# A change to a kernel

A Trainium2 kernel in Tile. Each change is traced through the code before it is run; then its result is given, and at the end why.

## The inputs

From the reference program:

~~~python
D_MODEL = 1024
BATCH = 1
SEQ = 512
DEPTH = 2
CHUNK = 64
N_META = 16
Q_BLOCK = 128
DIFF_HEADS = 4
DIFF_HEAD_DIM = 64
DIFF_V_DIM = 2 * DIFF_HEAD_DIM
FOX_HEADS = 8
FOX_HEAD_DIM = 64
DIFF_QK_W = DIFF_HEADS * 2 * DIFF_HEAD_DIM
DIFF_V_W = DIFF_HEADS * DIFF_V_DIM
FOX_W = FOX_HEADS * FOX_HEAD_DIM
EVEN_IN_W = 2 * DIFF_QK_W + DIFF_V_W + 3 * FOX_W + FOX_HEADS
EVEN_MIX_W = DIFF_V_W + FOX_W
RET_HEADS = 4
RET_QK_DIM = D_MODEL // RET_HEADS
RET_V_DIM = 2 * RET_QK_DIM
RET_QK_W = RET_HEADS * RET_QK_DIM
RET_V_W = RET_HEADS * RET_V_DIM
RET_IN_W = 2 * RET_QK_W + 2 * RET_V_W
D_FF = 4 * D_MODEL
N_EVEN = (DEPTH + 1) // 2
N_ODD = DEPTH // 2
DEEPNORM_ALPHA = (2 * DEPTH) ** 0.25
DEEPNORM_BETA = (8 * DEPTH) ** -0.25
LN_EPS = 1e-5
RMS_EPS = 1e-6
kernel_name = "hybrid_diff_fox_retention_deepnorm"
F32 = jnp.float32
_drawn_inputs = setup_inputs
def setup_inputs(seed: int = 0) -> dict:
    key = jax.random.key(seed)
    ks = jax.random.split(key, 13)
    def nrm(k, shape, scale):
        return jax.random.normal(k, shape, F32) * scale
    beta = DEEPNORM_BETA
    x = nrm(ks[0], (BATCH, SEQ, D_MODEL), 1.0)
    meta_tokens = nrm(ks[1], (N_META, D_MODEL), 1.0)
    even_col_scale = jnp.concatenate([
        jnp.ones((2 * DIFF_QK_W,), F32), jnp.full((DIFF_V_W,), beta, F32),
        jnp.ones((2 * FOX_W,), F32), jnp.full((FOX_W,), beta, F32),
        jnp.ones((FOX_HEADS,), F32)])
    even_w_in = nrm(ks[2], (N_EVEN, D_MODEL, EVEN_IN_W), D_MODEL ** -0.5) * even_col_scale
    even_f_bias = jnp.linspace(1.0, 6.0, FOX_HEADS, dtype=F32) + nrm(ks[3], (N_EVEN, FOX_HEADS), 0.1)
    diff_lambda = nrm(ks[4], (N_EVEN, 4, DIFF_HEAD_DIM), 0.1)
    diff_subln_g = 1.0 + nrm(ks[5], (N_EVEN, DIFF_V_DIM), 0.02)
    even_w_out = nrm(ks[6], (N_EVEN, EVEN_MIX_W, D_MODEL), EVEN_MIX_W ** -0.5 * beta)
    ret_col_scale = jnp.concatenate([
        jnp.ones((2 * RET_QK_W,), F32), jnp.full((RET_V_W,), beta, F32), jnp.ones((RET_V_W,), F32)])
    ret_w_in = nrm(ks[7], (N_ODD, D_MODEL, RET_IN_W), D_MODEL ** -0.5) * ret_col_scale
    ret_w_out = nrm(ks[8], (N_ODD, RET_V_W, D_MODEL), RET_V_W ** -0.5 * beta)
    ln_g = 1.0 + nrm(ks[9], (DEPTH, 2, D_MODEL), 0.02)
    ln_b = nrm(ks[10], (DEPTH, 2, D_MODEL), 0.02)
    ffn_w1 = nrm(ks[11], (DEPTH, D_MODEL, D_FF), D_MODEL ** -0.5 * beta)
    ffn_w2 = nrm(ks[12], (DEPTH, D_FF, D_MODEL), D_FF ** -0.5 * beta)
    return {"x": x, "meta_tokens": meta_tokens, "even_w_in": even_w_in, "even_f_bias": even_f_bias,
            "diff_lambda": diff_lambda, "diff_subln_g": diff_subln_g, "even_w_out": even_w_out,
            "ret_w_in": ret_w_in, "ret_w_out": ret_w_out, "ln_g": ln_g, "ln_b": ln_b,
            "ffn_w1": ffn_w1, "ffn_w2": ffn_w2}
def setup_inputs(seed=0):
    import zlib
    import numpy as np
    out = dict(_drawn_inputs(seed))
    spreads = {}
    factors = {'diff_lambda': 24.458, 'diff_subln_g': 8.0, 'even_f_bias': 3.433}
    for name, (base, spread) in spreads.items():
        noise = np.random.default_rng([zlib.crc32(name.encode()), seed]).standard_normal(out[name].shape)
        drawn = base * np.exp(spread * noise) if base else spread * noise
        out[name] = __import__('jax').numpy.asarray(drawn.astype(out[name].dtype))
    for name, factor in factors.items():
        out[name] = (out[name] * factor).astype(out[name].dtype)
    return out
~~~

## The kernel

This version passes the check below. Parts that the changes do not touch are left out, as marked.

~~~python
import math
from contextlib import ExitStack
import concourse.bass as bass
import concourse.tile as tile
from concourse import mybir
from concourse._compat import with_exitstack
F32 = mybir.dt.float32
F32R = mybir.dt.float32r
AF = mybir.ActivationFunctionType
ALU = mybir.AluOpType
AX = mybir.AxisListType
P = 128
D = 1024
KT = D // P
SEQ = 512
META = 16
L = SEQ + META
HALF = L // 2
STACK = 6 * META
PAIR = 36
CHUNK = 64
DIFF_HEADS = 4
FOX_HEADS = 8
RET_HEADS = 4
DFF = 4096
NG = 4
ALPHA = math.sqrt(2.0)
LAM_INIT = 0.8 - 0.6 * math.exp(0.0)
LN_EPS = 1e-5
RMS_EPS = 1e-6
BIG = 1.0e30
SQ_SCALE = 2.0 ** -40
N_STAG = 6
N_PRE = 3
LAST_SPLIT = 256
VAR_AT = 3
LAST_STEPS = (3, 4, 5, 6, 7)
LN_STEPS = (3, 5, 7)
WIDE = 3
SQ_AT = 0
POWER_AT = 1
NORM_AT = 2
GATE = mybir.DependencyInfo(mybir.DependencyClass.NoSync, mybir.DependencyReason.SCHED_ONLY)
def weight_plan():
    plan = []
    qa, ka, va, qb, kb, vb = (512 * i for i in range(6))
    def wide(name, c0):
        for kk in range(4):
            plan.append(("B", name, 0, 256 * kk, c0))
    def tall(name, c0, r0=0):
        plan.append(("A", name, 0, r0, c0))
    wide("even_w_in", va)
    for p in range(8):
        q0, k0 = (qa + P * p, ka + P * p) if p < 4 else (qb + P * (p - 4), kb + P * (p - 4))
        if p == 4:
            wide("even_w_in", vb)
        tall("even_w_in", q0)
        tall("even_w_in", k0)
    for f in range(KT):
        tall("even_w_out", P * f)
    def mlp(layer):
        def up(g, f):
            plan.append(("A", "ffn_w1", layer, 0, D * g + P * f))
        def down(g, f):
            plan.append(("A", "ffn_w2", layer, D * g, P * f))
        def quad(g, q):
            plan.append(("Q", "ffn_w1", layer, 0, D * g + 2 * P * q))
        for f in range(8):
            up(0, f)
        for g in range(NG):
            if g and g + 1 < NG:
                quad(g + 1, 0)
            for f in range(KT):
                down(g, f)
            if g + 1 < NG:
                for q in range(min(g, 1), 4):
                    quad(g + 1, q)
    mlp(0)
    def ret_qk(h):
        for base in (0, 1024):
            for t in range(2):
                tall("ret_w_in", base + 256 * h + P * t)
    ret_qk(0)
    for h in range(RET_HEADS):
        wide("ret_w_in", 2048 + 512 * h)
        for t in range(4):
            tall("ret_w_in", 4096 + 512 * h + P * t)
        if h + 1 < RET_HEADS:
            ret_qk(h + 1)
        if h % 2:
            for c in range(4):
                for g in (h - 1, h):
                    plan.append(("C", "ret_w_out", 0, 512 * g, 256 * c))
    mlp(1)
    return plan
def plan_tiles(plan):
    first, n = [], 0
    for item in plan:
        first.append(n)
        n += 2 if item[0] == "Q" else 1
    return first
@with_exitstack
def kernel_body(
    ctx: ExitStack,
    tc: tile.TileContext,
    x: bass.AP,
    w: bass.AP,
    wfb: bass.AP,
    fbias: bass.AP,
    lamv: bass.AP,
    subln: bass.AP,
    lnp: bass.AP,
    c_nb: bass.AP,
    c_fm: bass.AP,
    c_rd: bass.AP,
    c_rm: bass.AP,
    c_id: bass.AP,
    c_mb: bass.AP,
    c_sel: bass.AP,
    c_e4: bass.AP,
    out: bass.AP,
):
    nc = tc.nc
    act, dve = nc.scalar, nc.vector
    class Ordered:
        last = None
        on = False
        def put(self, ins):
            if self.on and self.last is not None:
                tc.add_manual_dep(ins.ins, self.last, GATE, reason="order")
            self.last = ins.ins.name
            return ins
        def matmul(self, *a, **k):
            return self.put(nc.tensor.matmul(*a, **k))
        def transpose(self, *a, **k):
            return self.put(nc.tensor.transpose(*a, **k))
    pe = Ordered()
    plan = weight_plan()
    first_tile = plan_tiles(plan)
    cpool = ctx.enter_context(tc.tile_pool(name="cpool", bufs=1))
    upool = ctx.enter_context(tc.tile_pool(name="upool", bufs=43))
    rpool = ctx.enter_context(tc.tile_pool(name="rpool", bufs=3))
    spool = ctx.enter_context(tc.tile_pool(name="spool", bufs=64))
    ps_mm = ctx.enter_context(tc.tile_pool(name="ps_mm", bufs=2, space=bass.MemoryType.PSUM))
    ps_s = ctx.enter_context(tc.tile_pool(name="ps_s", bufs=4, space=bass.MemoryType.PSUM))
    def both(dt=F32, name="u"):
        return upool.tile([P, 2, L], dt, tag="u", name=name)
    def two(dt=F32, name="u"):
        t = both(dt, name)
        return t[:, 0, :], t[:, 1, :]
    def flat(dt, name):
        return both(dt, name).rearrange("p a b -> p (a b)")[:, :1024]
    def raw_tile():
        return rpool.tile([P, 1024], F32, tag="raw", name="raw")
    def bank(name="bank"):
        return ps_s.tile([P, 512], F32, tag="s", name=name)
    def two_banks(name="mm"):
        return ps_mm.tile([P, 2, 512], F32, tag="mm", name=name)
    def small(shape, name="sm"):
        return spool.tile(shape, F32, tag="sm", name=name)
    def f(t):
        return t.bitcast(F32)
    def dup(t, n):
        return t.rearrange("p (o n) -> p o n", o=1).broadcast_to([P, 2, n])
    def use_log_exp(after=None):
        if after is None:
            act.preload_act_table_set("natural_log_exp_and_others")
        else:
            with tc.issue_after(after.ins):
                act.preload_act_table_set("natural_log_exp_and_others")
    queue = {"next": 0, "used": 0, "ready": []}
    def after(ins, before):
        tc.add_manual_dep(ins.ins, before.ins.name, GATE, reason="order")
    def prepare(load=nc.sync.dma_start):
        i = queue["next"]
        if i == len(plan):
            return
        queue["next"] += 1
        if plan[i][0] == "Q":
            quad = {}
            quad["steps"] = quad_steps(quad, first_tile[i])
            next(quad["steps"])
            queue["ready"].append(quad)
            return
        raw = raw_tile()
        load(out=raw, in_=w[first_tile[i]])
        if plan[i][1] == "even_w_in" and i > 5:
            queue["ready"].append(rounded(raw, w[first_tile[i]]))
        else:
            queue["ready"].append(halves(raw))
    def halves(raw):
        wh, wl = flat(F32R, "wh"), flat(F32R, "wl")
        act.copy(out=wh, in_=raw)
        dve.tensor_tensor(out=wl, in0=raw, in1=f(wh), op=ALU.subtract)
        return wh, wl
    def rounded(raw, source):
        wh, wl = flat(F32R, "wh"), flat(F32R, "wl")
        act.copy(out=wh, in_=raw)
        act.activation(out=wl, in_=f(wh), func=AF.Copy, scale=-1.0)
        nc.gpsimd.dma_start(out=wl, in_=source, accum_op=ALU.add)
        return wh, wl
    def quad_steps(quad, at):
        lo, hi = slice(0, 512), slice(512, 1024)
        r0, r1 = raw_tile(), raw_tile()
        nc.sync.dma_start(out=r0, in_=w[at])
        nc.sync.dma_start(out=r1, in_=w[at + 1])
        yield
        h, l = halves(r0)
        quad["11"], quad["22"] = (h[:, lo], l[:, lo]), (h[:, hi], l[:, hi])
        yield
        s0 = flat(F32, "sums")
        dve.tensor_tensor(out=s0.rearrange("p (a b) -> p a b", a=2), in0=r0.rearrange("p (a b) -> p a b", a=2),
                          in1=dup(r1[:, hi], 512), op=ALU.add)
        yield
        h, l = halves(s0)
        quad["c"], quad["a"] = (h[:, lo], l[:, lo]), (h[:, hi], l[:, hi])
        s1 = flat(F32, "sums")
        dve.tensor_tensor(out=s1[:, lo], in0=s0[:, hi], in1=r0[:, lo], op=ALU.add)
        yield
        dve.tensor_tensor(out=s1[:, hi], in0=s1[:, lo], in1=r1[:, lo], op=ALU.add)
        t = flat(F32R, "w12")
        act.copy(out=t[:, lo], in_=r1[:, lo])
        dve.tensor_tensor(out=t[:, hi], in0=r1[:, lo], in1=f(t)[:, lo], op=ALU.subtract)
        quad["12"] = t[:, lo], t[:, hi]
        yield
        h, l = halves(s1)
        quad["b"], quad["d"] = (h[:, lo], l[:, lo]), (h[:, hi], l[:, hi])
    def advance():
        for item in queue["ready"]:
            if isinstance(item, dict) and next(item["steps"], item) is not item:
                return
    def weights(kind, ahead=2):
        while queue["next"] < min(len(plan), queue["used"] + 1 + (1 if kind == "Q" else ahead)):
            prepare()
        assert plan[queue["used"]][0] == kind
        queue["used"] += 1
        if kind == "Q":
            quad = queue["ready"].pop(0)
            for _ in quad["steps"]:
                pass
            return quad
        wh, wl = queue["ready"].pop(0)
        k, n = {"A": (8, P), "B": (2, 512), "C": (4, 256)}[kind]
        return tuple(t.rearrange("p (k n) -> p k n", k=k, n=n) for t in (wh, wl))
    PASSES = ((0, 0), (0, 1), (1, 0))
    def product(outs, pairs, lo=0, hi=None):
        hi = len(pairs) if hi is None else hi
        for k in range(lo, hi):
            lhs, rhs = pairs[k]
            for i, (a, b) in enumerate(PASSES):
                for dst, sel in outs:
                    pe.matmul(dst, lhsT=lhs[a], rhs=sel(rhs[b]), start=k == 0 and i == 0,
                              stop=k == len(pairs) - 1 and i == 2)
    def cols(c0, n):
        return lambda t: t[:, c0:c0 + n]
    def stationary(wt, k):
        return [wt[0][:, k, :], wt[1][:, k, :]]
    def dense_parts(wt, xs, span):
        c0, n = span
        pairs = [[stationary(wt, k), xs[k]] for k in range(len(xs))]
        if n == L:
            ps = two_banks()
            outs = [(ps[:, 0, :HALF], cols(0, HALF)), (ps[:, 1, :HALF], cols(HALF, HALF))]
            return ps[:, :, :HALF], outs, pairs
        ps = bank()
        return ps[:, :n], [(ps[:, :n], cols(c0, n))], pairs
    def dense(wt, xs, span):
        ps, outs, pairs = dense_parts(wt, xs, span)
        product(outs, pairs)
        return ps
    def dense_steps(wt, xs, span, size, done):
        ps, outs, pairs = dense_parts(wt, xs, span)
        for lo in range(0, len(pairs), size):
            product(outs, pairs, lo, lo + size)
            if lo + size < len(pairs):
                yield
        done(ps)
    def run_all(steps):
        for _ in steps:
            pass
    def on(t, span):
        c0, n = span
        v = t[:, c0:c0 + n]
        if n == L:
            v = v.rearrange("p (a b) -> p a b", a=2)
        return v
    ident = cpool.tile([P, P], F32, name="ident")
    ones = cpool.tile([P, P], F32, name="ones")
    lnp_sb = cpool.tile([P, 4, 2, KT], F32, name="lnp_sb")
    sub_sb = cpool.tile([P, 1], F32, name="sub_sb")
    eps = cpool.tile([P, 1], F32, name="eps")
    lam = cpool.tile([P, 1], F32, name="lam")
    fb_sb = cpool.tile([FOX_HEADS, 1], F32, name="fb_sb")
    mb_sb = cpool.tile([META, 16, META], F32, name="mb_sb")
    sm_d = cpool.tile([META, 8, META], F32, name="sm_d")
    sm_f = cpool.tile([META, 8, META], F32, name="sm_f")
    e4_sb = cpool.tile([P, 4, PAIR], F32, name="e4_sb")
    wfb_sb = cpool.tile([P, KT, FOX_HEADS], F32, name="wfb_sb")
    wfb_h = cpool.tile([P, KT, FOX_HEADS], F32R, name="wfb_h")
    hm = cpool.tile([P, KT, STACK], F32R, name="hm")
    km = cpool.tile([P, 2, 2, STACK], F32R, name="km")
    wfb_l = cpool.tile([P, KT, FOX_HEADS], F32R, name="wfb_l")
    FULL = (0, L)
    use_log_exp()
    def split(src, dst=None, rows=slice(0, P), n=L):
        src = src[:, :n]
        h, l = dst or two(F32R, "s")
        act.copy(out=h[rows, :n], in_=src)
        dve.tensor_tensor(out=l[rows, :n], in0=src, in1=f(h)[rows, :n], op=ALU.subtract)
        return h, l
    def split_span(ps, span, scale=1.0, dst=None):
        h, l = dst or two(F32R, "s")
        act.activation(out=on(h, span), in_=ps, func=AF.Copy, scale=scale)
        if scale == 1.0:
            dve.tensor_tensor(out=on(l, span), in0=ps, in1=on(f(h), span), op=ALU.subtract)
        else:
            dve.scalar_tensor_tensor(out=on(l, span), in0=ps, scalar=scale, in1=on(f(h), span),
                                     op0=ALU.mult, op1=ALU.subtract)
        return h, l
    xs = []
    loads = {"last": None}
    def load(out, in_):
        dma = nc.sync.dma_start(out=out, in_=in_)
        if loads["last"] is not None:
            after(dma, loads["last"])
        loads["last"] = dma
        return dma
    prepare(load)
    for j in range(KT // 2):
        raw = both(F32, "xf")
        for i in range(2):
            load(raw[:, i, :], x[2 * j + i])
        for i in range(2):
            pair = both(F32R, "s")
            xs.append(split(raw[:, i, :], dst=(pair[:, 0, :], pair[:, 1, :])))
            act.copy(out=hm[:, 2 * j + i, :].rearrange("p (c a n) -> p a c n", c=3, a=2),
                     in_=f(pair)[:, :, :META].rearrange("p a (o n) -> p a o n", o=1).broadcast_to([P, 2, 3, META]))
# ... lines 338 to 361 left out
    def split_stack(src, low, n):
        t = two(F32R, "st")[0]
        act.copy(out=t[:STACK, :n], in_=src)
        rows = slice(32 * low, 32 * low + 32)
        dve.tensor_tensor(out=t[rows, :n], in0=src[rows, :], in1=f(t)[rows, :n], op=ALU.subtract)
        return t
    def value_part(ps, xs, k, t, w, n, i):
        if t == 4:
            pe.matmul(ps[:n, :], lhsT=hm[:, k, :n], rhs=w[i][:, k % 2, :], start=k == 0 and i == 0,
                      stop=k == KT - 1 and i == 1)
            return
        c0 = META + P * t
        a, b = PASSES[i]
        pe.matmul(ps, lhsT=xs[k][b][:, c0:c0 + P], rhs=w[a][:, k % 2, :], start=k == 0 and i == 0,
                  stop=k == KT - 1 and i == 2)
    def value_split(ps, t, n):
        if t < 4:
            return split(ps, n=512)
        return split_stack(ps[:n, :], 2, 512)
    def value_block(xs, wts, t, n=STACK):
        ps = bank("v_ps")
        for k in range(KT):
            for i in range(3 if t < 4 else 2):
                value_part(ps, xs, k, t, wts[k // 2], n, i)
        return value_split(ps, t, n)
    def value_streamed(xs):
        accs = [bank("v_ps") for _ in range(4)] + [two_banks("vm_ps")[:, 0, :]]
        for k in range(KT):
            if k % 2 == 0:
                wt = weights("B", ahead=3)
            order = [(t, i) for t in range(5) for i in range(3 if t < 4 else 2)]
            for t, i in order:
                value_part(accs[t], xs, k, t, wt, STACK, i)
        return [value_split(accs[t], t, STACK) for t in range(5)]
    va = value_streamed(xs)
    load_constants()
    def q_steps(size, into):
        return dense_steps(weights("A"), xs, FULL, size,
                           lambda ps: into.append(split_span(ps, FULL, scale=-0.125)))
    def k_steps(size, into):
        return dense_steps(weights("A"), xs, FULL, size, lambda ps: into.append(split_span(ps, FULL)))
    def lam_terms():
        prod = two(F32, "prod")[0][:, :64]
        dots = [small([P, 1], "dot") for _ in range(2)]
        for i in range(2):
            dve.tensor_tensor_reduce(out=prod, in0=lv_sb[:, 2 * i, :], in1=lv_sb[:, 2 * i + 1, :], scale=1.0,
                                     scalar=0.0, op0=ALU.mult, op1=ALU.add, accum_out=dots[i])
            act.activation(out=dots[i], in_=dots[i], func=AF.Exp)
        dve.scalar_tensor_tensor(out=lam, in0=dots[0], scalar=LAM_INIT, in1=dots[1], op0=ALU.add, op1=ALU.subtract)
    R8 = slice(0, FOX_HEADS)
    def forget_products():
        act.copy(out=wfb_h, in_=wfb_sb)
        dve.tensor_tensor(out=wfb_l, in0=wfb_sb, in1=f(wfb_h), op=ALU.subtract)
        ps = two_banks("fb_ps")
        product([(ps[R8, 0, :HALF], cols(0, HALF)), (ps[R8, 1, :HALF], cols(HALF, HALF))],
                [((wfb_h[:, k, :], wfb_l[:, k, :]), xs[k]) for k in range(KT)])
        z, e = two(F32, "fz")
        dve.tensor_scalar(out=on(z[R8], FULL), in0=ps[R8, :, :HALF], scalar1=fb_sb, scalar2=None, op0=ALU.add)
        return z, e
    def forget_sums(ze, into):
        z, e, t, r = (v[R8] for v in ze + two(F32, "ft"))
        dve.scalar_tensor_tensor(out=e, in0=z, scalar=-1.0, in1=z, op0=ALU.mult, op1=ALU.max)
        act.activation(out=e, in_=e, func=AF.Exp, scale=-1.0)
        yield
        dve.tensor_scalar(out=t, in0=e, scalar1=1.0, scalar2=None, op0=ALU.add)
        dve.tensor_scalar(out=r, in0=t, scalar1=-1.0, scalar2=None, op0=ALU.add)
        dve.tensor_tensor(out=e, in0=e, in1=r, op=ALU.subtract)
        yield
        act.activation(out=t, in_=t, func=AF.Ln)
        act.activation(out=r, in_=t, func=AF.Exp, scale=-1.0)
        dve.tensor_tensor(out=e, in0=e, in1=r, op=ALU.mult)
        yield
        dve.tensor_tensor(out=t, in0=t, in1=e, op=ALU.add)
        dve.scalar_tensor_tensor(out=z, in0=z, scalar=0.0, in1=t, op0=ALU.min, op1=ALU.subtract)
        yield
        dve.memset(r, 1.0)
        cum = two(F32, "cum")[0][R8]
        dve.tensor_tensor_scan(out=cum, data0=r, data1=z, initial=0.0, op0=ALU.mult, op1=ALU.add)
        base, stack = two(F32, "base")[0], two(F32R, "stack")[0]
        dve.memset(base[:64], 0.0)
        dve.memset(base[64:STACK], 1.0)
        act.copy(out=stack[:STACK], in_=base[:STACK])
        h, l = split(cum, rows=R8)
        yield
        act.copy(out=stack[R8], in_=f(h)[R8])
        act.copy(out=stack[32:32 + FOX_HEADS], in_=f(l)[R8])
        into.append(stack[:STACK])
    def forget_rows(srcs, table):
        selr = flat(F32R, "selr")[:STACK]
        act.copy(out=selr, in_=sel[:STACK])
        yield
        for g in range(4):
            sides = two(F32R, "rows")
            for side in range(2):
                ps = two_banks("rows_ps")
                m = 2 * g + side
                for b in range(2):
                    pe.matmul(ps[:, b, :HALF], lhsT=selr[:, P * m:P * m + P],
                              rhs=srcs[0][:, b * HALF:b * HALF + HALF], start=True, stop=True)
                act.copy(out=on(sides[side], FULL), in_=ps[:, :, :HALF])
                if side:
                    table.append(sides)
                yield
                if m == 1:
                    yield
    MAPS = [slice(64 * m, 64 * m + 64) for m in range(2)]
    def score_tiles(q, k, i, bias, fox, es):
        keys, c0 = META + P * (i + 1), META + P * i
        segs = [(0, keys)] if keys <= 512 else [(0, HALF), (HALF, HALF)]
        inits = [3.0e38, 3.0e38]
        pairs = [(q[a], k[b]) for a, b in PASSES] + ([fox] if fox is not None else [])
        for k0, n in segs:
            banks = [bank("s_ps") for _ in es]
            for j, (lhs, rhs) in enumerate(pairs):
                for ps, rows in zip(banks, MAPS):
                    pe.matmul(ps[:, :n], lhsT=lhs[rows, c0:c0 + P], rhs=rhs[rows, k0:k0 + n], start=j == 0,
                              stop=j == len(pairs) - 1)
            off = P * (3 - i) + k0
            for m, (ps, e) in enumerate(zip(banks, es)):
                low = small([P, 1], "low")
                dve.tensor_tensor_reduce(out=e[:, k0:k0 + n], in0=ps[:, :n], in1=bias[:, off:off + n], scale=1.0,
                                         scalar=inits[m], op0=ALU.add, op1=ALU.min, accum_out=low)
                inits[m] = low
        sums = []
        for e, low in zip(es, inits):
            sums.append(small([P, 1], "sum"))
            act.activation(out=e, in_=e, func=AF.Exp, bias=low, scale=-1.0, accum_out=sums[-1])
        return sums
    def key_tiles(tiles):
        return [tiles[0][:, :META + P], tiles[0][:, META + P:2 * META + 3 * P], tiles[1][:, :META + 3 * P], tiles[2]]
    def meta_scores(q, k, fox, slot, into):
        banks = [bank("sm_ps") for _ in MAPS]
        pairs = [(q[a], k[b]) for a, b in PASSES] + ([fox] if fox is not None else [])
        for j, (lhs, rhs) in enumerate(pairs):
            for ps, rows in zip(banks, MAPS):
                pe.matmul(ps[:META, :META], lhsT=lhs[rows, :META], rhs=rhs[rows, :META], start=j == 0,
                          stop=j == len(pairs) - 1)
        for m, ps in enumerate(banks):
            dve.tensor_tensor(out=into[:, (slot + m) % 8, :], in0=ps[:META, :META], in1=mb_sb[:, slot + m, :], op=ALU.add)
    def stacked(t, into, i):
        act.copy(out=into[:t.shape[0], STACK * i:STACK * i + STACK].rearrange("p (o n) -> p o n", n=META),
                 in_=t.rearrange("p (o n) -> p o n", o=1).broadcast_to([t.shape[0], STACK // META, META]))
    def turn(ps_list, copies, wide=True):
        banks = [[(0, i) for i in range(4)], [(1, 1), (1, 2), (1, 3), (3, 3)], [(2, 2), (2, 3)]]
        def flip(ps, blocks):
            for c, (j, i) in enumerate(blocks):
                pe.transpose(out=ps[:, P * c:P * c + P], in_=ps_list[i][:, META + P * j:META + P * j + P],
                             identity=ident)
        turned = []
        if wide:
            ps = two_banks("t_ps")
            h, l = (both(F32R, "turned")[:, :, :512] for _ in range(2))
            for b in range(2):
                flip(ps[:, b, :], banks[b])
            act.copy(out=h, in_=ps)
            dve.tensor_tensor(out=l, in0=ps, in1=f(h), op=ALU.subtract)
            turned = [(h[:, b, :], l[:, b, :]) for b in range(2)]
        for blocks in banks[len(turned):]:
            ps = bank("t_ps")
            flip(ps, blocks)
            turned.append(split(ps, n=P * len(blocks)))
        ps = bank("t_ps")
        for i in range(4):
            pe.transpose(out=ps[:STACK, P * i:P * i + P], in_=copies[:, STACK * i:STACK * i + STACK], identity=ident)
        turned.append(split_stack(ps[:STACK, :512], 1, 512))
        return turned
    def mix_values(turned, v, vc0, ps):
        spans = [(0, 0, P, 0, 512, 0), (1, 1, P, 0, 384, 128), (2, 2, P, 0, 256, 256), (1, 3, P, 384, 128, 384)]
        for s, (src, blk, rows, s0, n, o0) in enumerate(spans):
            for i, (a, b) in enumerate(PASSES):
                pe.matmul(ps[:, o0:o0 + n], lhsT=v[blk][a][:rows, vc0:vc0 + P], rhs=turned[src][b][:rows, s0:s0 + n],
                          start=s == 0 and i == 0, stop=False)
        pe.matmul(ps, lhsT=v[4][:STACK, vc0:vc0 + P], rhs=turned[3][:STACK, :512], start=False, stop=True)
    os_ = [None] * KT
    od_t = [both(F32, "od") for _ in range(2)]
    od = [od_t[h // 2][:, h % 2, :] for h in range(4)]
    def diff_scores(h, q, k, filler, previous):
        pools = [two(F32, "e") for _ in range(3)]
        maps = [key_tiles([t[m] for t in pools]) for m in range(2)]
        copies = two(F32, "copies")[0]
        sums = {}
        def finish(i):
            e0, e1 = maps[0][i], maps[1][i]
            r0, r1 = small([P, 1], "r"), small([P, 1], "r")
            dve.reciprocal(out=r1, in_=sums[i, 1])
            dve.tensor_tensor(out=r1, in0=r1, in1=lam, op=ALU.mult)
            act.activation(out=e1, in_=e1, func=AF.Copy, scale=r1)
            dve.reciprocal(out=r0, in_=sums[i, 0])
            dve.scalar_tensor_tensor(out=e0, in0=e0, scalar=r0, in1=e1, op0=ALU.mult, op1=ALU.subtract)
            stacked(e0[:, :META], copies, i)
        for i in range(4):
            sums[i, 0], sums[i, 1] = score_tiles(q, k, i, nb[h], None, [maps[m][i] for m in range(2)])
            if i:
                finish(i - 1)
            next(filler, None)
            if i == 1:
                previous()
        finish(3)
        return maps[0], copies
    def diff_meta_scores(h, q, k):
        meta_scores(q, k, None, 2 * h, sm_d)
    def diff_mix(h, turned):
        ps = bank("o_ps")
        mix_values(turned, va, P * h, ps)
        act.copy(out=od[h][:, META:], in_=ps)
    def meta_softmax(s, n):
        mn, sm, rs = (small([META, 8], nm)[:, :n] for nm in ("mmn", "msm", "mrs"))
        wide = lambda t: t.rearrange("p (a o) -> p a o", o=1).broadcast_to([META, n, META])
        dve.tensor_reduce(out=mn, in_=s, axis=AX.X, op=ALU.min)
        dve.tensor_tensor(out=s, in0=s, in1=wide(mn), op=ALU.subtract)
        act.activation(out=s, in_=s, func=AF.Exp, scale=-1.0)
        dve.tensor_reduce(out=sm, in_=s, axis=AX.X, op=ALU.add)
        dve.reciprocal(out=rs, in_=sm)
        dve.tensor_tensor(out=s, in0=s, in1=wide(rs), op=ALU.mult)
    def meta_turn(p, n):
        ps = bank("mt_ps")
        copies = two(F32, "copies")[0]
        for i in range(n):
            stacked(p[:, i, :], copies, i)
        for i in range(n):
            pe.transpose(out=ps[:STACK, META * i:META * i + META], in_=copies[:META, STACK * i:STACK * i + STACK],
                         identity=ident[:META, :META])
        return split_stack(ps[:STACK, :META * n], 1, META * n)
    def diff_meta_probs():
        meta_softmax(sm_d, 8)
        pairs = sm_d.rearrange("p (h m) k -> p h m k", m=2)
        dve.tensor_scalar(out=pairs[:, :, 1, :], in0=pairs[:, :, 1, :], scalar1=lam[:META], scalar2=None, op0=ALU.mult)
        pm = two(F32, "pm")[0][:META, :64].rearrange("p (a b) -> p a b", a=4)
        dve.tensor_tensor(out=pm, in0=pairs[:, :, 0, :], in1=pairs[:, :, 1, :], op=ALU.subtract)
        return pm
    def diff_meta_mix(pt):
        ps = bank("mo_ps")
        for h in range(4):
            pe.matmul(ps[:, META * h:META * h + META], lhsT=va[4][:STACK, P * h:P * h + P],
                      rhs=pt[:STACK, META * h:META * h + META], start=True, stop=True)
        for j in range(2):
            act.copy(out=od_t[j][:, :, :META],
                     in_=ps[:, 2 * META * j:2 * META * j + 2 * META].rearrange("p (a b) -> p a b", a=2))
    R4 = slice(0, PAIR)
    def diff_squares(sqs):
        sqs += [both(F32, "sq") for _ in range(2)]
        for sq, od in zip(sqs, od_t):
            dve.tensor_scalar(out=sq, in0=od, scalar1=2.0 ** 100, scalar2=-2.0 ** 100, op0=ALU.min, op1=ALU.max)
            act.activation(out=sq, in_=sq, func=AF.Square, scale=SQ_SCALE)
            yield
    def diff_power(sqs, into):
        ms = two_banks("ms_ps")
        for j, sq in enumerate(sqs):
            for i in range(2):
                h = 2 * j + i
                for b in range(2):
                    pe.matmul(ms[R4, b, :HALF], lhsT=e4_sb[:, h, :], rhs=sq[:, i, b * HALF:b * HALF + HALF],
                              start=h == 0, stop=h == 3)
        yield
        (m, k), (r, u), (v, _) = ((a[R4], b[R4]) for a, b in (two(F32, "m4"), two(F32, "r4"), two(F32, "v4")))
        dve.tensor_scalar(out=m.rearrange("p (a b) -> p a b", a=2), in0=ms[R4, :, :HALF], scalar1=2.0 ** 60,
                          scalar2=RMS_EPS * SQ_SCALE * SQ_SCALE, op0=ALU.min, op1=ALU.add)
        dve.tensor_scalar(out=k, in0=m, scalar1=2.0 ** -40, scalar2=2.0 ** 40 - 1.0, op0=ALU.is_lt, op1=ALU.mult)
        dve.scalar_tensor_tensor(out=u, in0=k, scalar=1.0, in1=m, op0=ALU.add, op1=ALU.mult)
        act.activation(out=r, in_=u, func=AF.Ln)
        yield
        act.activation(out=r, in_=r, func=AF.Exp, scale=-0.5)
        newton(r, u, v)
        dve.tensor_scalar(out=k, in0=k, scalar1=(2.0 ** 20 - 1.0) / (2.0 ** 40 - 1.0), scalar2=1.0, op0=ALU.mult,
                          op1=ALU.add)
        dve.tensor_tensor(out=r, in0=r, in1=k, op=ALU.mult)
        dve.tensor_scalar(out=k, in0=m, scalar1=2.0 ** 41, scalar2=None, op0=ALU.is_lt)
        dve.tensor_tensor(out=r, in0=r, in1=k, op=ALU.mult)
        dve.tensor_scalar(out=sub_sb, in0=sub_sb, scalar1=(1.0 - LAM_INIT) * SQ_SCALE, scalar2=None, op0=ALU.mult)
        t, b4 = two(F32R, "rh")
        b4 = b4[R4, :512].rearrange("p (a b) -> p a b", a=4)
        act.copy(out=b4, in_=b4_sb[R4])
        act.copy(out=t[R4], in_=r)
        low = slice(32, PAIR)
        dve.tensor_tensor(out=t[low], in0=r[low], in1=f(t)[low], op=ALU.subtract)
        into += [t[R4], b4]
    def diff_norm(r, b4):
        for h in range(4):
            bc = two_banks("bc_ps")
            for b in range(2):
                pe.matmul(bc[:, b, :HALF], lhsT=b4[:, h, :], rhs=r[:, b * HALF:b * HALF + HALF],
                          start=True, stop=True)
            dve.scalar_tensor_tensor(out=on(od[h], FULL), in0=on(od[h], FULL), scalar=sub_sb, in1=bc[:, :, :HALF],
                                     op0=ALU.mult, op1=ALU.mult)
            os_[h] = split(od[h])
            yield
            if h == 2:
                yield
    def newton(r, v, u):
        dve.tensor_tensor(out=u, in0=r, in1=r, op=ALU.mult)
        dve.tensor_tensor(out=u, in0=u, in1=v, op=ALU.mult)
        dve.tensor_scalar(out=u, in0=u, scalar1=-0.5, scalar2=1.5, op0=ALU.mult, op1=ALU.add)
        dve.tensor_tensor(out=r, in0=r, in1=u, op=ALU.mult)
    def fox_scores(pair, q, k, filler):
        pools = [two(F32, "e") for _ in range(3)]
        maps = [key_tiles([t[m] for t in pools]) for m in range(2)]
        copies = two(F32, "copies")
        sums = []
        def finish(i):
            for m in range(2):
                r = small([P, 1], "r")
                dve.reciprocal(out=r, in_=sums[i][m])
                dve.tensor_scalar(out=maps[m][i], in0=maps[m][i], scalar1=r, scalar2=None, op0=ALU.mult)
                stacked(maps[m][i][:, :META], copies[m], i)
        for i in range(4):
            sums.append(score_tiles(q, k, i, fm, fox_rows[pair], [t[i] for t in maps]))
            if i:
                finish(i - 1)
            next(filler, None)
        next(filler, None)
        next(filler, None)
        finish(3)
        meta_scores(q, k, fox_rows[pair], 8 + 2 * pair, sm_f)
        return list(zip(maps, copies))
    def fox_mix(h, turned):
        rows = slice(64 * (h % 2), 64 * (h % 2) + 64)
        if h % 2 == 0:
            os_[4 + h // 2] = two(F32R, "o")
        dh, dl = os_[4 + h // 2]
        ps = bank("o_ps")
        mix_values(turned, vb, P * (h // 2), ps)
        act.copy(out=dh[rows, META:], in_=ps[rows, :])
        dve.tensor_tensor(out=dl[rows, META:], in0=ps[rows, :], in1=f(dh)[rows, META:], op=ALU.subtract)
    def fox_meta_probs(h0, h1):
        p = sm_f[:, h0:h1, :]
        meta_softmax(p, h1 - h0)
        return p
    def fox_meta_mix(h0, h1, pt):
        ps = bank("mo_ps")
        for h in range(h0, h1):
            c = META * (h - h0)
            pe.matmul(ps[:, c:c + META], lhsT=vb[4][:STACK, P * (h // 2):P * (h // 2) + P],
                      rhs=pt[:STACK, c:c + META], start=True, stop=True)
        for h in range(h0, h1):
            rows = slice(64 * (h % 2), 64 * (h % 2) + 64)
            dh, dl = os_[4 + h // 2]
            src = ps[rows, META * (h - h0):META * (h - h0) + META]
            act.copy(out=dh[rows, :META], in_=src)
            dve.tensor_tensor(out=dl[rows, :META], in0=src, in1=f(dh)[rows, :META], op=ALU.subtract)
    got = []
    run_all(q_steps(8, got))
    run_all(k_steps(8, got))
    lam_terms()
    def qk_filler(into):
        yield from q_steps(2, into)
        yield
        yield from k_steps(2, into)
    def value_filler(bw, into):
        for t in range(4):
            into.append(value_block(xs, bw, t))
            yield
    def alternate(*steps):
        live = list(steps)
        while live:
            for part in list(live):
                if next(part, live) is live:
                    live.remove(part)
            yield
    def first_of(steps, n):
        for _ in range(n):
            next(steps, None)
            yield
    waiting = rows = None
    fox_rows, sums = [], []
    bw, vb = None, []
    pe.on = True
    for h in range(4):
        q, k = got
        got = []
        if h < 3:
            filler = qk_filler(got)
            if h == 0:
                next(filler)
            if h == 1:
                filler = alternate(filler, forget_sums(fb_ps, sums))
            if h == 2:
                rows = forget_rows(sums, fox_rows)
                filler = alternate(filler, first_of(rows, 7))
        else:
            bw = [weights("B") for _ in range(4)]
            filler = alternate(value_filler(bw, vb), rows)
        es = diff_scores(h, q, k, filler, lambda: waiting is None or diff_mix(h - 1, waiting))
        run_all(filler)
        if h == 0:
            fb_ps = forget_products()
        diff_meta_scores(h, q, k)
        if h == 2:
            sums = None
            for _ in range(2):
                prepare()
        waiting = turn(*es)
    fb_ps = None
    pm = diff_meta_probs()
    vb.append(value_block(xs, bw, 4))
    bw = None
    run_all(q_steps(8, got))
    pt = meta_turn(pm, 4)
    run_all(k_steps(8, got))
    diff_mix(3, waiting)
    waiting = None
    diff_meta_mix(pt)
    pm = pt = nb = None
    y_t = []
    early, sqs, r4 = [], [], []
    def some(parts):
        for lo in (0, 2, 4):
            product(parts[1], parts[2], lo, lo + 2)
            yield
    def chained(*steps):
        for part in steps:
            yield from part
            yield
    for pair in range(4):
        q, k = got
        got = []
        if pair < 3:
            filler = qk_filler(got)
        else:
            for j in range(KT // 2):
                t = both(F32, "y")
                for i in range(2):
                    nc.sync.dma_start(out=t[:, i, :], in_=x[2 * j + i])
                y_t.append(t)
            early += [dense_parts(weights("A"), os_[:6] + [None] * 2, FULL) for _ in range(2)]
            filler = chained(*[some(parts) for parts in early])
        if pair == SQ_AT:
            filler = alternate(filler, diff_squares(sqs))
        if pair == POWER_AT:
            filler = alternate(filler, diff_power(sqs, r4))
        if pair == NORM_AT:
            filler = alternate(filler, diff_norm(*r4))
        es = fox_scores(pair, q, k, filler)
        q = k = None
        if pair % 2:
            pm = fox_meta_probs(2 * pair - 2, 2 * pair + 2)
        turned = []
        for m in range(2):
            turned.append(turn(*es[m], pair < WIDE))
            es[m] = None
            next(filler, None)
        run_all(filler)
        if pair > 1:
            pt = meta_turn(pm, 4)
        for m in range(2):
            fox_mix(2 * pair + m, turned[m])
            turned[m] = None
        if pair > 1:
            fox_meta_mix(4 * pair - 8, 4 * pair - 4, pt)
        fox_rows[pair] = None
    q = k = got = sqs = r4 = fm = fox_rows = xs = None
    pm = pt = turned = es = filler = sel = lv_sb = b4_sb = None
    va = vb = None
    pe.on = False
    y = [y_t[k // 2][:, k % 2, :] for k in range(KT)]
    def rsqrt_of(ps, n, scale, eps_col):
        (r, v), (u, _) = ((a[:, :n], b[:, :n]) for a, b in (two(F32, "rs"), two(F32, "ru")))
        dve.tensor_scalar(out=v, in0=ps[:, :n], scalar1=scale, scalar2=(LN_EPS, RMS_EPS)[eps_col],
                          op0=ALU.mult, op1=ALU.add)
        act.activation(out=r, in_=v, func=AF.Ln)
        act.activation(out=r, in_=r, func=AF.Exp, scale=-0.5)
        newton(r, v, u)
        return r
    def sum_rows(acc, n):
        ps = bank("sum_ps")
        pe.matmul(ps[:, :n], lhsT=ones, rhs=acc[:, :n], start=True, stop=True)
        return ps
    def tile_sum(tiles, n):
        acc = tiles[0]
        for t in tiles[1:]:
            dve.tensor_tensor(out=acc, in0=acc, in1=t, op=ALU.add)
        dve.tensor_tensor(out=acc[:, 0, :], in0=acc[:, 0, :], in1=acc[:, 1, :], op=ALU.add)
        return acc[:, 0, :]
    def layer_norm(span, li, hs):
# ... lines 835 to 855 left out
        def exact(j):
# ... lines 857 to 865 left out
            dve.tensor_tensor(out=hl, in0=t, in1=f(hh), op=ALU.subtract)
            if li == 1 and c0 == 0:
                for i, v in enumerate((hh, hl)):
                    dst = hm[:, 2 * j:2 * j + 2, :].rearrange("p k (c a n) -> p k c a n", c=3, a=2)
# ... lines 870 to 881 left out
    def last_norm(span):
# ... lines 883 to 911 left out
        (m, mm), (r, v), (u, _) = ((a[:, :n], b[:, :n]) for a, b in (two(F32, "m"), two(F32, "rs"), two(F32, "ru")))
# ... lines 913 to 926 left out
        for j, t in enumerate(ts):
# ... lines 928 to 930 left out
            for i in range(2):
                k = 2 * j + i
                g, b = lnp_sb[:, 3, 0, k:k + 1], lnp_sb[:, 3, 1, k:k + 1]
                if i and j != 2:
                    lines.append(dve.tensor_scalar(out=t[:, i, :], in0=t[:, i, :], scalar1=g, scalar2=b,
                                                   op0=ALU.mult, op1=ALU.add))
# ... lines 937 to 939 left out
    def new_hidden():
        tiles = [(both(F32R, "hh"), both(F32R, "hl")) for _ in range(KT // 2)]
        return tiles, [(tiles[k // 2][0][:, k % 2, :], tiles[k // 2][1][:, k % 2, :]) for k in range(KT)]
    def step(norm, times=1):
        for _ in range(times):
            next(norm, None)
    def interleave(runs, norm):
        for i, run in enumerate(runs):
            run(i)
            if i in (0, 3):
                step(norm)
        step(norm)
# ... lines 952 to 956 left out
        held = [(get(), run) for get, run in jobs[n - skip:]]
# ... lines 958 to 964 left out
        def later(i):
            held[i][1](held[i][0], b)
            if i + N_PRE < len(held):
                prepare()
            if i + n in steps:
                step(second)
        interleave([later] * len(held), first)
        return second
    def early_highs(wt, xs, span, norm=None):
# ... lines 974 to 980 left out
        for at, (k, i) in enumerate(order):
            lhs, rhs = pairs[k]
            a, b = PASSES[i]
            for dst, sel in outs:
                pe.matmul(dst, lhsT=lhs[a], rhs=sel(rhs[b]), start=at == 0, stop=at == 3 * KT - 1)
            if norm is not None and at == 0:
                step(norm)
        return ps
    def begin(jobs, xs, a, b, norm):
        held = [(get(), put) for get, put in jobs]
        for i, (wt, put) in enumerate(held):
            put(early_highs(wt, xs, a, None if i else norm), a)
            if i == VAR_AT:
                step(norm)
        step(norm)
        for wt, put in held:
            put(early_highs(wt, xs, b), b)
            prepare()
    def add_into(y, scale):
        def put(ps, span):
            if scale is None:
                dve.tensor_tensor(out=on(y, span), in0=on(y, span), in1=ps, op=ALU.add)
            else:
                dve.scalar_tensor_tensor(out=on(y, span), in0=on(y, span), scalar=scale, in1=ps,
                                         op0=ALU.mult, op1=ALU.add)
        return put
    def job(xs, put, kind="A"):
        return (lambda: weights(kind), lambda wt, span: put(dense(wt, xs, span), span))
# ... lines 1009 to 1011 left out
    def squared(dst):
        def put(ps, span):
            r, s = two(F32, "relu")
            n = span[1]
            a = r[:, :n].rearrange("p (a b) -> p a b", a=2) if n == L else r[:, :n]
            act.activation(out=a, in_=ps, func=AF.Relu)
            gh, gl = (t[:, span[0]:span[0] + n] for t in dst)
            act.activation(out=gh, in_=r[:, :n], func=AF.Square)
            dve.tensor_tensor(out=s[:, :n], in0=r[:, :n], in1=r[:, :n], op=ALU.mult)
            dve.tensor_tensor(out=gl, in0=s[:, :n], in1=f(gh), op=ALU.subtract)
        return put
    def combined(a, b, into):
        (c1, n), (c2, _) = a, b
# ... lines 1025 to 1040 left out
    def quad_up(hs, ts, a, b, dst, between):
        (c1, n), (c2, _) = a, b
        quad = weights("Q")
        def plain(k0, c):
            return [tuple(t[:, c:c + n] for t in hs[k0 + k]) for k in range(4)]
        def mixed(which):
            m, c = which // 2, n * (which % 2)
            return [tuple(t[:, k % 2, c:c + n] for t in ts[2 * (k // 2) + m]) for k in range(4)]
        def multiply(ps, name, xs, first):
            wt = quad[name]
            for k in range(4):
                for i, (p, q) in enumerate(PASSES):
                    pe.matmul(ps, lhsT=wt[p][:, P * k:P * k + P], rhs=xs[k][q], start=first and k == 0 and i == 0, skip_group_check=not first,
                              stop=k == 3 and i == 2)
            advance()
        pa, pc = bank("qa")[:, :n], bank("qc")[:, :n]
# ... lines 1057 to 1075 left out
        def finish():
            multiply(pc, "22", mixed(3), False)
            dve.tensor_tensor(out=r[:, 1, one], in0=pc, in1=t, op=ALU.subtract)
            rs, hs_, ls = (x[:, :, c1:c1 + 2 * n] for x in (r, gh, gl))
            act.activation(out=rs, in_=rs, func=AF.Relu)
            act.activation(out=hs_, in_=rs, func=AF.Square)
            act.activation(out=rs, in_=rs, func=AF.Square)
            dve.tensor_tensor(out=ls, in0=rs, in1=f(hs_), op=ALU.subtract)
        return finish
    def mlp(hs, full, a, b, norm, gs, steps=LN_STEPS):
        ts = []
        mix = combined(a, b, ts)
        while len(gs) < 8:
# ... lines 1089 to 1092 left out
            for _ in range(4):
                next(mix, None)
        run_all(mix)
        left = {"finish": lambda: None}
        def between():
            left["finish"]()
            left["finish"] = lambda: None
        def quads(into, n):
            for _ in range(n):
                gh, gl = both(F32R, "g"), both(F32R, "g")
                left["finish"] = quad_up(hs, ts, a, b, (gh, gl), between)
                into += [(gh[:, i, :], gl[:, i, :]) for i in range(2)]
        for g in range(NG):
            nxt = []
            if g and g + 1 < NG:
                quads(nxt, 1)
            jobs = [job(gs, add_into(y[k], ALPHA if g == 0 else None)) for k in range(KT)]
# ... lines 1110 to 1129 left out
    def mlp_start(hs, a, b, norm):
        gs = [two(F32R, "g") for _ in range(N_STAG)]
        begin([(lambda: weights("A"), squared(d)) for d in gs], hs, a, b, norm)
        return gs
# ... lines 1134 to 1148 left out
    def ret_consts(h):
        d, m = two(F32, "rd")
        nc.sync.dma_start(out=d[:, :512], in_=c_rd[h])
        nc.sync.dma_start(out=m[:STACK, :512], in_=c_rm[h])
        return d, m
    def ret_qk():
        dst = [two(F32R, "qk") for _ in range(4)]
        for t in range(4):
            span = S_FULL if t < 2 else FULL
            split_span(dense(weights("A"), hs, span), span, dst=dst[t])
        return dst[:2], dst[2:]
# ... lines 1160 to 1198 left out
    def ret_values(turned, v):
        os_, sqs = [], []
        for j in range(2):
            o, sq = both(F32, "o")[:, :, :512], both(F32, "sq")[:, :, :512]
            for i in range(2):
                ps = bank("o_ps")
                mix_values(turned, v, P * (2 * j + i), ps)
                act.copy(out=o[:, i, :], in_=ps)
            act.activation(out=sq, in_=o, func=AF.Square)
            os_.append(o)
            sqs.append(sq)
        return os_, sqs
# ... lines 1211 to 1231 left out
        held = []
        def out_job(c):
            t, j = c // 2, c % 2
            def get():
                if len(held) == t:
                    held.append([weights("C") for _ in range(2)])
                return held[t]
            def run(wts, span):
                c0, n = span
                ps = bank()
                pairs = [(stationary([p[:, :, P * j:P * j + P] for p in wts[i // 4]], i % 4), ys[i]) for i in range(8)]
                product([(ps[:, :n], cols(c0 - META, n))], pairs)
                add_into(y[c], scale)(ps[:, :n], span)
# ... lines 1245 to 1282 left out
def kernel(**inputs):
# ... lines 1284 to 1289 left out
    tiles = []
# ... lines 1291 to 1312 left out
    c_rm = np.stack([np.tile(np.exp(lg * (i + META - m)) / 16.0, (STACK // META, 1)) for lg in log_gamma])
# ... lines 1314 to 1332 left out
    layout = {
        "x": np.ascontiguousarray(x.T).reshape(KT, P, L),
        "w": np.stack(tiles),
        "wfb": given["even_w_in"][0][:, 3072:].reshape(KT, P, FOX_HEADS).transpose(1, 0, 2),
        "fbias": given["even_f_bias"][0].reshape(FOX_HEADS, 1),
        "lamv": np.broadcast_to(given["diff_lambda"][0], (P, 4, 64)),
# ... lines 1339 to 1351 left out
    for name, a in layout.items():
        a = np.ascontiguousarray(a)
        arrays[f"in_{name}"] = a
        args.append(nc.dram_tensor(f"in_{name}", a.shape, mybir.dt.from_np(a.dtype), kind="ExternalInput").ap())
    args.append(nc.dram_tensor("out", (KT, P, SEQ), F32, kind="ExternalOutput").ap())
# ... lines 1357 to 1362 left out
~~~

## The check

Each version is built for the chip and then run in the instruction-level simulator with its race detector on. The run must end, and the outputs must be finite and agree with the reference within bounds. A version can fail by a data race, a semaphore race, a deadlock, NaN or inf, wrong values, a read of memory that it has not written, or a refusal by the build. The simulator fills memory that was never written with NaN and refuses most reads of bytes that still belong to an earlier tile. Tile gives a tile its slot at its first write; tiles of one tag take their slots in the order in which the code first writes them, while other ready work may be reordered; a deadlock over slots is found when the kernel is built.

## Change 1, to the kernel above

~~~diff
--- before.py
+++ after.py
@@ -553,7 +553,7 @@
             sums[i, 0], sums[i, 1] = score_tiles(q, k, i, nb[h], None, [maps[m][i] for m in range(2)])
             if i:
                 finish(i - 1)
-            next(filler, None)
+                next(filler, None)
             if i == 1:
                 previous()
         finish(3)
@@ -667,9 +667,9 @@
             sums.append(score_tiles(q, k, i, fm, fox_rows[pair], [t[i] for t in maps]))
             if i:
                 finish(i - 1)
+                next(filler, None)
+        for _ in range(3):
             next(filler, None)
-        next(filler, None)
-        next(filler, None)
         finish(3)
         meta_scores(q, k, fox_rows[pair], 8 + 2 * pair, sm_f)
         return list(zip(maps, copies))
~~~

### Trace

1. Hunk 1 (`diff_scores`): `next(filler, None)` moves under `if i:`, so the filler advances at i = 1, 2, 3 and no longer at i = 0. Hunk 2 (`fox_scores`): the loop advance also moves under `if i:`, and the two trailing advances become three. No shape, index, pool size or semaphore is edited. What moves is the code order of filler matmuls (PSUM tag "mm", or tag "s" for value blocks), weight preparation and "u" tile writes against the score code.

2. Counts in `diff_scores`. Before: four advances, then `run_all(filler)`. After: three, then `run_all(filler)`. Does any product get lost? `run_all` drains the generator before `diff_meta_scores`, so `got` holds q and k, `sums` is filled at h=1, and `rows`, cut at 7 steps by `first_of`, is exhausted at h=3. `fox_rows` has its four entries and `vb` its four blocks, with the fifth appended later. Nothing is dropped.

3. Counts in `fox_scores`. Before: 4 + 2 = 6. After: 3 + 3 = 6. The filler state on reaching `finish(3)` and `turn` is identical, so the "mm" occupancy that a wide `turn` meets is unchanged. `r4` is filled in pair 1 and used in pair 2; `os_[:6]` is complete before pair 3. These reads still follow their writers.

4. Does PSUM order tangle? `pe.on` fixes PE program order. Scores use tag "s": two banks per segment, and at i=3 keys = 528 gives two segments of 264, four banks in all, against 4 buffers. `diff_mix` and each value block take one "s" bank and finish with it inside their own call. The filler's dense accumulator spans steps, but it is "mm", which no score writes. In pair 1, step 1 writes the q accumulator and `ms_ps`, two of two slots; `ms` is read in step 2, and k starts at step 5 after q is split. That sequence inside the filler is untouched. No wait cycle appears here.

5. Does "u" pressure (43 slots) rise? `key_tiles` puts i=0,1 in pool 0, i=2 in pool 1 and i=3 in pool 2; `copies` is first written in `finish(0)`. A q/k filler relative to step 3 stands at 0; step 4 frees two weight tiles and adds one q tile (-1); step 5 prepares a pair (+1). At h=0, one step is taken early, so pool 2 is now written after filler step 3 rather than 4, one tile higher. Yet both versions reach step 5 with every pool live, one tile higher again. That place closes on the unchanged later peak.

6. At h=1 `forget_sums` is largest in its fifth step (cum, base, stack, split), which ran in `run_all` before and still does. At h=2 and h=3 the row and value steps only accumulate tiles, and the new order allocates them later. `previous()` at i=1 now follows one step instead of two, so less is held before the old turned tiles are released.

7. Pair 1 is the tightest change. `diff_power` step 2 first writes m4 and r4; step 3 first writes v4 and rh and ends the first three. Before, step 3 preceded the i=3 scores; now pool 2 is written while m4, r4 live, and v4 and rh follow. New local level: 3 pools + copies + 4 = 8 over the base, filler at 0. Does it pass the old peak? Later in the same pair, the two wide turns make 4 tiles each while the shared pools and copies live: 3 + 1 + 8 + rh = 13, less q, k and the row tile (3) = 10, plus 1 for the filler at step 7. The new level 8 stays under 11, a peak both versions reach with the same base.

8. Pair 0: `sqs` tiles are written one step later. Pair 2: at the i=3 scores `diff_norm` has done two steps instead of three, holding one fewer net tile. Pair 3: both early accumulators fill "mm" across the end, and `pair < WIDE` is false there, so `turn` needs none. These hold.

9. Data hazards: `finish` still reads `sums` and the maps after their scores, and `sqs` are read by `diff_power` in the next pair. `small` tiles are not used by these fillers, so tag "sm" keeps its order. Tile derives the semaphores from the accesses; no manual wait went away.

10. Weighing: the riskiest new state is pool 2 written beside m4, r4 in pair 1, and step 7 bounds it by the later turns. `run_all(filler)` closes the missing advance. The arithmetic is unchanged, and a pass is forecast.

Verdict before the run: it passes the check (chance of passing: 95 in 100).

### Result

The version deadlocked.

~~~text
DeadlockException: Deadlock detected!
Tile raw_2066 (needed by I-2067, InstDMACopy from kernel.py::186) is waiting for a slot of tag 'raw' (without tag= or offset=, a tile's tag is its name) of pool 'rpool' (bufs=3); all of that tag's slots are held by raw_1734, raw_1806, raw_1935.
Tile e_1415 (needed by I-1570, InstCustomDveAnt from kernel.py::482) is waiting for a slot of tag 'u' of pool 'upool' (bufs=43); all of that tag's slots are held by copies_1416, e_1413, e_1414, fm_162, lv_b4_158, nb_161, od_331, od_332, rows_1195, rows_1295, rows_1328, rows_1556, s_103, s_116, s_120, s_1272, s_133, s_1345, s_137, s_1482, s_150, s_154, s_1553, s_301, s_304, s_307, s_310, s_99, selr_1142, st_313, stack_993, wh_1124, wh_1277, wh_1360, wh_1367, wh_1401, wh_1408, wl_1125, wl_1278, wl_1361, wl_1368, wl_1402, wl_1409.
Tile v_ps_1597 (needed by I-1598, InstMatmult from kernel.py::134) is waiting for a slot of tag 's' of pool 'ps_s' (bufs=4); all of that tag's slots are held by s_ps_1561, s_ps_1562, s_ps_1573, s_ps_1574.
If the tiles on a line above must be live at the same time, raise bufs= for their tag or give some of them another tag.
  line 1357, in kernel: with tile.TileContext(nc, schedule_with_timeline_sim=True) as tc:
~~~

## Trying a fix

The "u" line lists 43 held tiles. `e_1415` is the third `e` pool, first written by the i=3 scores at h=3. Its reduce must free an `s_ps` bank before `v_ps_1597`, value block 2, can start; behind that in PE order is the seventh-index row product (m=7), last reader of `selr_1142` and `stack_993`. The moved `next(filler, None)` in `diff_scores` gives two advances before those scores, not three: blocks 0 and 1, rows 5 and 6. Before, block 2 added one tile and m=7 freed two: 43+1-2=42, plus `e_1415` 43; now 44. `raw_2066` only queues behind. A repair must finish m=7 within two advances. `first_of(rows, 8)` does it: m=5 moves to h=2 and writes the other half of `rows_1328`, costing no tile.

~~~diff
--- before.py
+++ after.py
@@ -737,5 +737,5 @@
             if h == 2:
                 rows = forget_rows(sums, fox_rows)
-                filler = alternate(filler, first_of(rows, 7))
+                filler = alternate(filler, first_of(rows, 8))
         else:
             bw = [weights("B") for _ in range(4)]
~~~

At h=3 the two advances now run m=6 and m=7, so `selr` and `stack` go before the i=3 scores: 41 tiles, 42 with `e_1415`. The fourth rows tile comes one advance earlier; it may wait for the old turned tiles, but the matmuls of `diff_mix` need only PSUM and existing slots, so they can release them. At h=2, m=5 takes the "mm" bank beside the k product. A tighter point in the fox part is the remaining risk; its counts look lower. Chance of passing: 86 in 100.

The patched version passed the check.

The run confirms that eight steps of `rows` at h = 2 suffice with both hunks in place; the patched version was not run on a chip. For the check it cures the fault: the last readers of two tiles now precede the blocked scores. Every moved advance stays; only m = 5 loses its place beside h = 3. The try's "must finish m=7 within two advances" is too strict: putting the third advance back ahead of the i = 3 scores would restore the order that stood there before the change. The run does not measure how many slots remain, and neither hunk was tested alone.

## Why change 1 failed

The rule that decides is in the check's description: a tile takes its slot at its first write, in code order within its tag. Before the change, the last readers of two "u" tiles stood ahead of the write of the third `e` pool. After the change they stand behind the i = 3 scores and value block 2. `pe.on` keeps TensorE in code order, so the scheduler could not bring them ahead of block 2, and block 2 needs a bank that the scores hold until their reduce can write the third `e` pool.

On a chip. The build stops while the instructions are being ordered, so no program exists and nothing reaches a chip.

The trace in hindsight. Step 6 went wrong: "At h=2 and h=3 the row and value steps only accumulate tiles, and the new order allocates them later." A delayed step was assumed to hold less. Counting the yields of `forget_rows` (one for `selr`, eight sides, one extra after m = 1) against `first_of(rows, 7)` would have shown three sides left for h = 3, the last of which frees more tiles than its advance adds.

Step 4 counted four "s" banks for the i = 3 scores, then wrote "No wait cycle appears here". It did not ask what happens if their reader cannot get its "u" slot while the next value block needs a bank.

Step 7 named pair 1 the "tightest change", and step 10 rested the pass on it. The message stops earlier, at h = 3, and the patched version passes with the hunk in `fox_scores` in place. Step 2's totals hold, but totals do not show the order of releases.

To carry over. When a generator's step is moved past a tile's first write in a nearly full pool, count the tiles that the step frees as well as those it makes. Then check whether the freeing instruction, or one ordered ahead of it, waits on anything that only the instruction without a slot can release, such as a PSUM bank.
